# Hybrid transformer layer: gated-delta and softmax attention mixer with gated feed-forward

A Trainium2 kernel in Tile, and a series of changes to it. Each change is traced through the code, then its result is given.

The kernel runs one layer in phases: modulation and early head projections, key/value/query projections for attention, attention woven with other projections, a gated delta scan, the output projection and a gated feed-forward part. Most large products split each fp32 operand into a high and a low F32R part, and `mm3` sums three matmuls into one PSUM bank; the ScalarE and VectorE move results back to SBUF. Tile pools open and close phase by phase, so a later pool takes the bytes of a closed one, and DRAM tiles such as `atd` or `tdr` carry data between phases. Tile's dependency tracking orders the engines, while `pinned[0]` keeps chosen TensorE instructions in program order. Inside a tag whose slots are all held, a new tile gets its slot when an earlier tile's last use, read or write, is done.

## The inputs

The reference program's inputs, by name, type and shape:

~~~text
x: float32 [1, 512, 1024]
c: float32 [1, 1024]
ctx: float32 [1, 256, 1024]
c_ctx: float32 [1024]
w_mod: float32 [1, 1024, 6144]
b_mod: float32 [1, 6144]
w_in: float32 [1, 1024, 7712]
q_norm_w: float32 [1, 128]
k_norm_w: float32 [1, 128]
conv_qkv_w: float32 [1, 3, 3072]
a_log: float32 [1, 2, 8]
dt_bias: float32 [1, 2, 8]
gdn_norm_w: float32 [1, 128]
w_pa: float32 [1, 1024, 1024]
w_pd: float32 [1, 1024, 1024]
w_out: float32 [1, 1024, 1024]
w_up: float32 [1, 1024, 5632]
ffn_conv_w: float32 [1, 3, 5632]
ffn_conv_b: float32 [1, 5632]
w_down: float32 [1, 2816, 1024]
final_norm_w: float32 [1024]
~~~

## The kernel

This version passes the check below. Parts that the changes do not touch are left out, as marked.

~~~python
from contextlib import ExitStack
import concourse.bass as bass
import concourse.tile as tile
from concourse import mybir
F32 = mybir.dt.float32
F32R = mybir.dt.float32r
AF = mybir.ActivationFunctionType
ALU = mybir.AluOpType
AX = mybir.AxisListType
PSUM = bass.MemoryType.PSUM
DRAM = bass.MemoryType.DRAM
P = 128
D = 1024
KT = 8
NL = 512
NCX = 256
NA = NL + NCX
DFF = 2816
NFF = DFF // P
EPS = 1e-6
HD = 128
NH = 8
NP = 4
BIG = 1e30
NG, NX = 4, 1
NRM = "dve"
SOLVE = 2500000
POPS = (1, 3, 5, 7)
CHUNK, WK, W0, W1, RI, RS, RO = 1, 24, 66, 0, 3.0, 2.8, 2.0
RI0 = 2.4
NB = 6 - NX
POOLW = 0
KV = 10
GN = ''
FKS = '4466'
ORD = 'd4 g0 x0 x1 x2 x3 m0 x4 x5 x6 x7 x8 a1 x9 x10 x11 y0 b1 p0 m1 y1 p1 g2 p2 m2 y2 p3 g3 q4 m3 y3 r4 p5 p6 p7'
RK = 1.0
HB = 2
WS = [1.0, 1.0, 1.0]
WY = [2.0, 2.4, 0.8, 0.8, 1.0, 2.4]
TG = 1
WHB = 3
PMB = 1
XV, YV = 4, 0
NS = 2
MPA, MPD = .25, .14
DA = '203242'
DAT = [(int(DA[i]), int(DA[i + 1])) for i in range(0, len(DA), 2)]
KPIN, LAG, FQ = 1, 3, 0
LPIN = 1
LORD = 'w0 w1 x0 x1 x2 w2 w3 h0 h1 w4 w5 w6 w7'
WB = 6
P0 = 1
GL = 4
UH = 3
OH = 3
D0, D1 = 4, 10
U0, U1 = 2, 5
RW = 10
AKP = 18
SPOOL = [int(c) for c in '123']
AP2 = 7
PIN = 1
RA = .6
F0, F1, F2, F3 = 3, 1, 1, 1
HCO, QO = 16, 16
AQ, AK, AM, AR = 24, 10, 32, 10
C_ID, C_ONE, C_MS, C_MI, C_TRI = 0, 128, 256, 512, 768
C_COS, C_SIN, C_END = 1024, 1536, 2048
S_BMOD, S_CW, S_FW, S_FB, S_GNW, S_FNW, S_C, S_END = 0, 48, 120, 252, 296, 297, 305, 321
R_QW, R_QS, R_KW, R_KS, R_A, R_DT, R_C, R_END = 0, 128, 256, 384, 512, 528, 544, 1568
def hybrid_layer_body(tc, x, ctxt, xT, consts, cols, rows, w_mod1, w_mod2, w_av, w_aq, w_cm, w_pa, w_pd, w_out,
                      w_up, w_down, outT, dbg=None):
    nc = tc.nc
    V, A, G, SP = nc.vector, nc.scalar, nc.gpsimd, nc.sync
    pinned = [False]
    class Ordered:
        def matmul(self, *a, **k):
            i = nc.tensor.matmul(*a, **k)
            return tc.keep_in_program_order(i) if pinned[0] else i
        def transpose(self, *a, **k):
            i = nc.tensor.transpose(*a, **k)
            return tc.keep_in_program_order(i) if pinned[0] else i
    T = Ordered()
# ... lines 85 to 90 left out
    def dump(name, ap):
        if dbg is not None and name in dbg:
            SP.dma_start(dbg[name], ap)
    def tt(out, a, b, op, eng=None):
        (eng or V).tensor_tensor(out=out, in0=a, in1=b, op=op)
    def ts(out, a, s1, op0, s2=None, op1=None, eng=None):
        if op1 is None:
            (eng or V).tensor_scalar(out=out, in0=a, scalar1=s1, scalar2=None, op0=op0)
        else:
            (eng or V).tensor_scalar(out=out, in0=a, scalar1=s1, scalar2=s2, op0=op0, op1=op1)
    def stt(out, a, s, b, op0, op1):
        V.scalar_tensor_tensor(out=out, in0=a, scalar=s, in1=b, op0=op0, op1=op1)
    def act(out, a, f=AF.Copy, **kw):
        A.activation(out, a, f, **kw)
    def split(hi, lo, src):
        act(hi, src)
        tt(lo, src, hi, ALU.subtract)
    def mm3(ps, wh, wl, xh, xl, k, n):
        T.matmul(ps, wh, xh, start=(k == 0), stop=False)
        T.matmul(ps, wh, xl, start=False, stop=False)
        T.matmul(ps, wl, xh, start=False, stop=(k == n - 1))
    def mm(ps, a, b, start=True, stop=True):
        T.matmul(ps, a, b, start=start, stop=stop)
    with es:
        cp = es.enter_context(tc.tile_pool(name="cp", bufs=1))
        dp = es.enter_context(tc.tile_pool(name="dp", bufs=1, space=DRAM))
        ws = es.enter_context(tc.tile_pool(name="ws", bufs=2))
        ps_es = ExitStack()
        mmp = ps_es.enter_context(tc.tile_pool(name="mmp", bufs=2, space=PSUM, side="right", reuse_waits="tile"))
        xps = ps_es.enter_context(tc.tile_pool(name="xps", bufs=NX, space=PSUM, side="right", reuse_waits="tile"))
        def first():
            return tc.high_priority(offset=2000000)
        def sooner():
            return tc.high_priority(offset=3000000)
        def solver():
            return tc.high_priority(offset=SOLVE)
        def early():
            return tc.high_priority(offset=1000000)
        cr = es.enter_context(tc.tile_pool(name="cr", bufs=1, side="right"))
        cst = cr.tile([P, C_TRI], F32, name="cst")
# ... lines 131 to 136 left out
        cpad = cp.tile([P, S_END + 128], F32, name="col")
# ... lines 138 to 142 left out
        mhalf = cp.tile([P, 32], F32, name="mhalf")
# ... lines 144 to 149 left out
        mod = cr.tile([P, 48], F32, name="mod")
        modc = cp.tile([P, 16], F32, name="modc")
# ... lines 152 to 155 left out
        def two(pool, k, by, name):
            t = pool.tile([P, 2 * k * NL + 64], F32R, align_bytes=512, name=name)
            return [t[:, by // 4 + i * k * NL:by // 4 + (i + 1) * k * NL].rearrange("p (k n) -> p k n", n=NL) for i in range(2)]
        def transpose(out, in_):
            T.transpose(out, in_, ident)
        def mbank():
            return mmp.tile([P, 512], F32, name="mb", tag="mm")
        def m2bank():
            return mmp2.tile([P, 512], F32, name="mc", tag="mc")
        def xbank():
            return xps.tile([P, 4, P], F32, name="xb", tag="x")
        flat = lambda t: t.rearrange("p a b -> p (a b)")
        def load_w(src, nk=KT, pool=None, bufs=OH, n=None):
            raw = ws.tile([P, 1024], F32, name="wraw", tag="wraw", bufs=2)
            hi = (pool or ws).tile([P, 1024], F32R, name="whi", tag="whi", bufs=bufs if pool else 3)
            lo = (pool or ws).tile([P, 1024], F32R, name="wlo", tag="wlo", bufs=bufs if pool else 3)
            n = n or nk * P
            with first() if pool is None else ExitStack():
                SP.dma_start(raw[:, 0:n], src)
                act(hi[:, 0:n], raw[:, 0:n])
                tt(lo[:, 0:n], raw[:, 0:n], hi[:, 0:n], ALU.subtract, G if pinned[0] and POOLW else V)
            return hi, lo
# ... lines 178 to 182 left out
        tdr = [dp.tile([P, NL], F32, name=f"tdr{i}") for i in range(2 * KT)]
        gdr = [dp.tile([P, NL], F32, name=f"gdr{i}") for i in range(NH)]
        gamdr = dp.tile([96, P], F32, name="gamdr")
        kTd = [dp.tile([P, NA], F32, name=f"kTd{i}") for i in range(NH)]
        qTd = [dp.tile([P, NL], F32, name=f"qTd{i}") for i in range(NH)]
        ktd = [dp.tile([P, NA], F32, name=f"ktd{i}") for i in range(NH)]
        vtd = [dp.tile([P, NA], F32, name=f"vtd{i}") for i in range(NH)]
        szd = [dp.tile([P, NL], F32, name=f"szd{i}") for i in range(NH)]
        atd = [dp.tile([P, NL], F32, name=f"atd{i}") for i in range(NH)]
        beta = cr.tile([P, 96], F32, name="beta")
        gam = cr.tile([P, 96], F32, name="gam")
        ngam = cp.tile([P, 96], F32, name="ngam")
        eg = cp.tile([P, 96], F32, name="eg")
        kdec = cp.tile([P, 96], F32, name="kdec")
        hks = [(cp if i else cr).tile([P, 6], F32, name=f"hk{i}") for i in range(NH)]
        glast = cp.tile([P, 96], F32, name="glast")
        qsc = [cp.tile([P, 8], F32, name=f"qsc{i}") for i in range(4)]
        rkk = [cp.tile([P, 6], F32, name=f"rkk{i}") for i in range(NH)]
        rkq = [cp.tile([P, 4], F32, name=f"rkq{i}") for i in range(NH)]
        hx_es = ExitStack()
        hxp = hx_es.enter_context(tc.tile_pool(name="hxp", bufs=1, side="right"))
        hxH = hxp.tile([P, KT, NL], F32R, name="hxH")
        hxL = Pairs()
        hx_pair = lambda dt: hxp.tile([P, 2, NL], dt, name="hxL", tag="hxL", bufs=KT // 2)
        st_es = ExitStack()
        stp = st_es.enter_context(tc.tile_pool(name="stp", bufs=1, side="right", reuse_waits="tile"))
        hc_es = ExitStack()
        hcp = hc_es.enter_context(tc.tile_pool(name="hcp", bufs=1, side="right"))
        hcH = hcp.tile([P, KT, NCX], F32R, name="hcH")
        hcL = Pairs()
        hc_pair = lambda dt: hcp.tile([P, 2, NCX], dt, name="hcL", tag="hcL", bufs=KT // 2)
        def cbuf():
            return stp.tile([P, NA], F32, name="co", tag="co", bufs=3)
# ... lines 216 to 236 left out
        def conv_proj(tile_idx, out, with_ctx):
# ... lines 238 to 240 left out
            t1 = stp.tile([P, NA], F32, name="t1", tag="t1", bufs=2)
# ... lines 242 to 246 left out
        def tokens(h, part, src):
            n = 4 if part == 0 else 6
            if part != 2:
                kss = stp.tile([P, 6], F32, name="gkss", tag="gkss", bufs=2)
            if part != 0:
                o = cbuf()
            def piece(c0, m):
                pb = xbank()
                for i in range(m):
# ... lines 256 to 281 left out
        late, tick, age, chunk = [], [0], [AK], [CHUNK]
        def defer(fn, age):
            late.append((tick[0] + age, fn))
        def flush(n=99):
# ... lines 286 to 296 left out
        def z_proj(h):
            ps = mbank()
            yield from gemm_steps(ps, load_w(w_cm[24 + h]), hxH, hxL)
            with first():
                tz = stp.tile([P, 512], F32, name="tz", tag="t1", bufs=2)
# ... lines 302 to 305 left out
        def gate_proj(c, pool=None):
            ps = mbank()
            yield from gemm_steps(ps, load_w(w_cm[32 + c]), hxH, hxL)
            with first():
                o = pool.tile([P, NL], F32, name="go", tag="gt", bufs=2) if pool else cbuf()
                act(o[:, 0:NL], ps, AF.Tanh, scale=0.5)
                SP.dma_start(tdr[c], o[:, 0:NL])
        def late_mods():
            cw = lmp[0].tile([P, D], F32, name="cw")
            ms = lmp[0].tile([P, 32], F32, name="ms")
            def row():
                return lmp[0].tile([P, D], F32, name="wl", tag="wl", bufs=2)
            SP.dma_start(cw, rows[R_C:R_END].partition_broadcast(P))
            th = row()
            act(th, cw, AF.Tanh, scale=0.5)
            stt(cw, th, 1.0, cw, ALU.add, ALU.mult)
            yield
            for j in range(24):
                wl = row()
                SP.dma_start(wl, w_mod2[j])
                tc.keep_in_program_order(V.scalar_tensor_tensor(out=wl, in0=wl, scalar=0.5, in1=cw, op0=ALU.mult, op1=ALU.mult,
                                                                accum_out=ms[:, j:j + 1]))
                if j % 8 == 7:
                    tt(mod[:, 9 + j:17 + j], ms[:, j - 7:j + 1], col[:, S_BMOD + 9 + j:S_BMOD + 17 + j], ALU.add)
                yield
        def gate_mods(pool, fs):
            two_rows = lambda: fs.tile([P, 2, D], F32, name="wl2", tag="ot")
            cw = pool.tile([P, D], F32, name="cw2")
            ms = pool.tile([P, 8], F32, name="ms2")
            SP.dma_start(cw, rows[R_C:R_END].partition_broadcast(P))
            th = two_rows()
            act(th[:, 0], cw, AF.Tanh, scale=0.5)
            stt(cw, th[:, 0], 1.0, cw, ALU.add, ALU.mult)
            yield
            for j in range(0, 8, 2):
                wl = two_rows()
                SP.dma_start(wl, w_mod2[24 + j:26 + j].rearrange("j p d -> p j d"))
                yield
                for i in range(2):
                    tc.keep_in_program_order(V.scalar_tensor_tensor(out=wl[:, i], in0=wl[:, i], scalar=0.5, in1=cw, op0=ALU.mult,
                                                                    op1=ALU.mult, accum_out=ms[:, j + i:j + i + 1]))
                yield
            tt(mod[:, 40:48], ms, col[:, S_BMOD + 40:S_BMOD + 48], ALU.add)
        lm_es, lmp, mods, mcount = ExitStack(), [], late_mods(), [0.0]
        def more_mods(rate):
            mcount[0] += rate
            while mcount[0] >= 1:
                mcount[0] -= 1
                next(mods, None)
# ... lines 355 to 359 left out
        tbp = tb_es.enter_context(tc.tile_pool(name="tbp", bufs=1, side="right"))
        tabs = tbp.tile([P, 2, 512], F32, name="tabs")
        wrow = tbp.tile([P, 512], F32, name="wrow")
        m1_es = ExitStack()
        with m1_es:
            m1 = m1_es.enter_context(tc.tile_pool(name="m1", bufs=1))
            mps = m1_es.enter_context(tc.tile_pool(name="mps", bufs=NB, space=PSUM))
# ... lines 367 to 373 left out
            for op in LORD.split():
                i = int(op[1])
                with sooner():
                    if op[0] == "w":
                        wms.append(m1.tile([P, 4, 512], F32, name="wm", tag="in", bufs=WB))
                        ordered_load(wms[i], w_mod1[i // 2, i % 2])
                    elif op[0] == "h":
                        h, part = order[i]
                        raw = ws.tile([P, 1024], F32, name="wraw", tag="wraw", bufs=2)
                        ordered_load(raw, w_cm[8 * part + h])
                    else:
                        xs.append(m1.tile([P, 2, D], F32, name="xs", tag="in", bufs=WB))
                        ordered_load(xs[i], x[:, 2 * i - 2:2 * i, :] if i else ctxt)
                if op[0] == "h":
                    with first():
                        hi, lo = (m1.tile([P, 1024], F32R, name=n, tag=n, bufs=NS) for n in ("whi", "wlo"))
# ... lines 390 to 395 left out
            cs = m1.tile([P, 16], F32, name="cs")
# ... lines 397 to 399 left out
            cs4 = m1.tile([P, KT, 4], F32R, name="cs4")
            split(cs4[:, :, 0:2], cs4[:, :, 2:4], cs.rearrange("p (k two) -> p k two", two=2))
            ss = m1.tile([P, 6], F32, name="ss")
            rs = m1.tile([P, 6], F32, name="rs")
# ... lines 404 to 412 left out
            def gemv(nb, k0=0, k1=KT):
                if k0 == 0:
                    mpm[nb] = mps.tile([P, 512], F32, name="pm", tag="pm", bufs=PMB)[0:4]
                ps = mpm[nb]
                for k in range(k0, k1):
# ... lines 418 to 421 left out
                    if j == 0:
                        wmh = m1.tile([P, 2, 512], F32R, name="wmh", tag="wmh", bufs=WHB)
                        wml = m1.tile([P, 2, 512], F32R, name="wml", tag="wml", bufs=WHB)
# ... lines 425 to 428 left out
                if k1 == KT:
                    mrows[nb] = m1.tile([4, 512], F32, name="mrow", tag="mrow", bufs=2)
                    act(mrows[nb], ps)
            def mod_cols(nb, mrow):
# ... lines 433 to 437 left out
                for j, md in enumerate((mod, modc)):
                    tt(m2(md, 0)[:, :, ks], p4[:, :, :, j], m2(col, S_BMOD)[:, :, ks], ALU.add)
                    tt(m2(md, 0)[:, :, ks], p4[:, :, :, 2 + j], m2(md, 0)[:, :, ks], ALU.add)
            sides = ((hxH, hxL, mod, hx_pair), (hcH, hcL, modc, hc_pair))
            stash = [[pair(F32) for _ in range(KT // 2)] for pair in (hx_pair, hc_pair)]
            hcp.tile([P, HCO], F32, name="hco")
            def x_cols(j):
                i, kp = j // 4, j % 4
                dst = stash[1][kp] if i == 0 else stash[0][kp][:, :, 256 * i - 256:256 * i]
                pt = mps.tile([P, 2, 256], F32, name="pt", tag="pt", bufs=NB - PMB - NS)
                for a in range(2):
                    for t in range(2):
                        transpose(pt[:, a, t * P:(t + 1) * P], xs[i][:, t, wsl(2 * kp + a)])
                if j % 2 or j < XV:
                    act(dst, pt)
                else:
                    V.tensor_copy(dst, pt)
            def modulate(kp):
                for (hh, hl, md, pair), st in zip(sides, stash):
                    n = hh.shape[2]
                    hfs = []
                    for a in range(2):
                        k = 2 * kp + a
                        hf = m1.tile([P, n], F32, name="hf", tag="hf%d" % n, bufs=HB)
                        if n == NL or YV:
                            ts(hf, st[kp][:, a, :], md[:, 8 + k:9 + k], ALU.mult, md[:, k:k + 1], ALU.add,
                               G if YV == 2 and n < NL else V)
                        else:
                            act(hf, st[kp][:, a, :], AF.Identity, scale=md[:, 8 + k:9 + k], bias=md[:, k:k + 1])
                        hfs.append(hf)
                    hl.append(pair(F32R))
                    for a in range(2):
                        split(hh[:, 2 * kp + a, :], hl[kp][:, a, :], hfs[a])
            hps = []
            def early_proj(k, heads=slice(0, NS)):
                if not hps:
                    for _ in range(NS):
                        hps.append((mbank(), mps.tile([P, NCX], F32, name="pc", tag="pc", bufs=NS)))
                for (ps, pc), (hi, lo) in list(zip(hps, hw))[heads]:
                    mm3(pc, hi[:, wsl(k)], lo[:, wsl(k)], hcH[:, k, :], hcL[:, k, :], k, KT)
                    mm3(ps, hi[:, wsl(k)], lo[:, wsl(k)], hxH[:, k, :], hxL[:, k, :], k, KT)
            pinned[0] = True
            mrows, mpm = {}, {}
            wz = hxH[:, 5, :]
            V.memset(wz.bitcast(F32), 0.0)
            def warm(n):
                pz = mps.tile([P, 512], F32, name="pt", tag="pt", bufs=NB - PMB - NS)
                for i in range(4 * n):
                    mm(pz, wz[:, 0:P], wz)
            def step(what, i):
# ... lines 488 to 505 left out
                elif what in "qr":
                    early_proj(i, slice(0, 1) if what == "q" else slice(1, NS))
                else:
                    early_proj(i)
            for op in ORD.split():
                step(op[0], int(op[1:]))
            pinned[0] = False
            for (h, part), (ps, pc) in zip(order[:NS], hps):
                o = cbuf()
                t1 = stp.tile([P, NA], F32, name="t1", tag="t1", bufs=2)
# ... lines 516 to 522 left out
        def decays(g1):
            rowt = g1.tile([P, 32], F32, name="rowt")
            SP.dma_start(rowt, rows[R_A:R_C].partition_broadcast(P))
            trt = g1.tile([P, 2, P], F32, name="trt")
            SP.dma_start(flat(trt), consts[:, C_TRI:C_COS])
            tri = (trt[:, 0, :], trt[:, 1, :])
            psc = g1.tile([P, 6, 32], F32, name="psc")
            yield psc
            da = g1.tile([P, 96], F32, name="da")
            e1 = g1.tile([P, 96], F32, name="e1")
            s1 = g1.tile([P, 96], F32, name="s1")
            s2 = g1.tile([P, 96], F32, name="s2")
            pl = g1.tile([P, 96], F32, name="pl")
            v4 = lambda t: t.rearrange("p (d h c) -> p d h c", d=2, h=8)
            for d in range(2):
                act(v4(beta)[:, d], psc[:, :, d * 8:d * 8 + 8].rearrange("p c h -> p h c"), AF.Tanh, scale=0.5)
                tt(v4(da)[:, d], psc[:, :, 16 + d * 8:24 + d * 8].rearrange("p c h -> p h c"),
                   rowt[:, 16 + d * 8:24 + d * 8].unsqueeze(2).to_broadcast([P, 8, 6]), ALU.add)
            ts(beta, beta, 1.0, ALU.add, 0.5, ALU.mult)
            act(rowt[:, 0:16], rowt[:, 0:16], AF.Exp)
            act(e1, da, AF.Abs)
            act(e1, e1, AF.Exp, scale=-1.0)
            ts(s1, e1, 2.0, ALU.add)
            V.reciprocal(s1, s1)
            tt(s1, s1, e1, ALU.mult)
            tt(s2, s1, s1, ALU.mult)
            ts(pl, s2, 1.0 / 15, ALU.mult)
            for c in (13, 11, 9, 7, 5, 3):
                stt(pl, pl, 1.0 / c, s2, ALU.add, ALU.mult)
            stt(pl, pl, 1.0, s1, ALU.add, ALU.mult)
            ts(pl, pl, 2.0, ALU.mult)
            stt(da, da, 0.0, pl, ALU.max, ALU.add)
            for d in range(2):
                tt(v4(da)[:, d], v4(da)[:, d], rowt[:, d * 8:d * 8 + 8].unsqueeze(2).to_broadcast([P, 8, 6]), ALU.mult)
            ts(da, da, -1.0, ALU.mult)
            dump("la", da)
            dump("beta", beta)
            yield
            pg = mbank()
            mm(pg[:, 0:48], tri[0], da[:, 0:48])
            mm(pg[:, 48:96], tri[1], da[:, 48:96])
            mm(pg[:, 128:224], ones, da)
            V.tensor_copy(gam, pg[:, 0:96])
            ts(ngam, gam, -1.0, ALU.mult)
            act(eg, gam, AF.Exp)
            tt(kdec, pg[:, 128:224], gam, ALU.subtract)
            act(kdec, kdec, AF.Exp)
            act(glast, pg[:, 128:224], AF.Exp)
            yield
            pgt = xbank()[0:96, 0, :]
            T.transpose(pgt, gam, ident)
            gsb = g1.tile([96, P], F32, name="gsb")
            V.tensor_copy(gsb, pgt)
            SP.dma_start(gamdr, gsb)
        at_es = ExitStack()
        ap_ = at_es.enter_context(tc.tile_pool(name="ap", bufs=1))
        KH = ap_.tile([P, 2, NA], F32R, name="KH")
        KL = ap_.tile([P, 2, NA], F32R, name="KL")
        VH = ap_.tile([P, 6, 256], F32R, name="VH")
        VL = ap_.tile([P, 6, 256], F32R, name="VL")
        ap_.tile([P, QO], F32, name="qo")
        QH = [ap_.tile([P, 2, NL], F32R, name=f"QH{i}") for i in range(4)]
        QL = [ap_.tile([P, 2, NL], F32R, name=f"QL{i}") for i in range(4)]
        kv_es = ExitStack()
        with kv_es:
            kvp = kv_es.enter_context(tc.tile_pool(name="kvp", bufs=1, reuse_waits="tile"))
            kps = kv_es.enter_context(tc.tile_pool(name="kps", bufs=1, space=PSUM, reuse_waits="tile"))
            qA = kvp.tile([P, 512], F32, name="qA")
            qB = kvp.tile([P, 512], F32, name="qB")
            kA = kvp.tile([P, 512], F32, name="kA")
            kB = kvp.tile([P, 512], F32, name="kB")
# ... lines 594 to 604 left out
            def columns(blk, t, qt, pt=None):
                if pt is None:
                    pt = kps.tile([P, 2, P], F32, name="pt", tag="pt", bufs=2)
                for j in range(2):
                    transpose(pt[:, j, :], qt[:, j * 128:j * 128 + 128])
                ts_ = slice(t * P, t * P + P)
                hi, lo = (KH, KL) if blk == 0 else (QH[blk - 2], QL[blk - 2])
                split(hi[:, :, ts_], lo[:, :, ts_], pt)
            pend, dec = [], decays(kvp)
            pinned[0] = KPIN
            psc = next(dec)
            for blk in range(6):
                if blk == 1:
# ... lines 618 to 621 left out
                for t in range(6 if blk < 2 else 4):
                    pq = kps.tile([P, 288], F32, name="pq", tag="pq", bufs=NB - 2)[:, 0:wn]
# ... lines 624 to 626 left out
                    for k in range(KT):
# ... lines 628 to 630 left out
                        T.matmul(pq, xl[:, k, sl], hi[:, wsl], start=False, stop=False)
                        T.matmul(pq, xh[:, k, sl], lo[:, wsl], start=False, stop=(k == KT - 1))
                    if len(pend) >= LAG:
                        columns(*pend.pop(0))
                    if (blk, t) in DAT:
                        next(dec, None)
                    if blk == 1:
                        split(VH[:, t, :], VL[:, t, :], pq[:, 0:256])
                        V.tensor_copy(psc[:, t, :], pq[:, 256:288])
                        continue
                    qt = ap_.tile([P, 256], F32, name="qt", tag="qt", bufs=LAG + 1)
                    tmp = kvp.tile([P, 256], F32, name="qtmp", tag="qtmp", bufs=2)
                    if blk == 0:
                        ss = kvp.tile([P, 2], F32, name="kss", tag="kss", bufs=2)
                        rk = kvp.tile([P, 2], F32, name="rk", tag="rk", bufs=2)
# ... lines 646 to 666 left out
            for i in range(FQ):
                next(fillA, None)
            pinned[0] = False
        tb_es.close()
        with at_es:
            at2 = at_es.enter_context(tc.tile_pool(name="at2", bufs=1, reuse_waits="tile"))
            aps = at_es.enter_context(tc.tile_pool(name="aps", bufs=1, space=PSUM, reuse_waits="tile"))
            def scores(h, t):
                sl = slice(t * P, t * P + P)
                pS = aps.tile([P, 1024], F32, name="pS", tag="pS")
                for (c0, n) in ((0, 512), (512, 256)):
                    o, kh, kl = pS[:, c0:c0 + n], KH[:, h // 4, c0:c0 + n], KL[:, h // 4, c0:c0 + n]
                    T.matmul(o, QH[h // 2][:, h % 2, sl], kh, start=True, stop=False)
                    T.matmul(o, QH[h // 2][:, h % 2, sl], kl, start=False, stop=False)
                    T.matmul(o, QL[h // 2][:, h % 2, sl], kh, start=False, stop=True)
                return pS
            def abank():
                return aps.tile([P, 512], F32, name="ab", tag="ab", bufs=NB - 2)
            hold = {}
            def norm(pm, r):
                if NRM == "act":
                    act(pm, pm, AF.Copy, scale=r)
                else:
                    ts(pm, pm, r, ALU.mult, eng=G if NRM == "pool" else V)
            def probs(h, t, pm):
                if t == 0:
                    hold["ao"] = at2.tile([P, NL], F32, name="ao", tag="ao", bufs=2)
                if t % 2 == 0:
                    hold["PH"] = at2.tile([P, 6, 256], F32R, name="PH", tag="PH", bufs=2)
                    hold["PL"] = at2.tile([P, 6, 256], F32R, name="PL", tag="PL", bufs=2)
                ao, PH, PL = hold["ao"], hold["PH"], hold["PL"]
                sl = slice((t % 2) * P, (t % 2) * P + P)
                for (k0, n) in ((0, 4), (4, 2)):
                    pt = abank()
                    for i in range(n):
                        transpose(pt[:, i * P:(i + 1) * P], pm[:, (k0 + i) * 128:(k0 + i + 1) * 128])
                    split(PH[:, k0:k0 + n, sl], PL[:, k0:k0 + n, sl], v3(pt[:, 0:n * P]))
                def values():
                    po = abank()[:, 0:256]
                    vs = slice((h // 4) * 128, (h // 4) * 128 + 128)
                    for i in range(6):
                        T.matmul(po, VH[:, i, vs], PH[:, i, :], start=(i == 0), stop=False)
                        T.matmul(po, VH[:, i, vs], PL[:, i, :], start=False, stop=False)
                        T.matmul(po, VL[:, i, vs], PH[:, i, :], start=False, stop=(i == 5))
                    act(ao[:, (t // 2) * 256:(t // 2) * 256 + 256], po)
                    if t == 3:
                        SP.dma_start(atd[h], ao)
                return values if t % 2 == 1 else None
            def softmax(h, t, pS):
                mx = at2.tile([P, 4], F32, name="mx", tag="mx", bufs=4)
                pm = at2.tile([P, NA], F32, name="pm", tag="pm", bufs=3)
                sc = qsc[h // 2][:, 2 * t + h % 2:2 * t + h % 2 + 1]
                with sooner():
                    V.tensor_reduce(out=mx[:, 0:1], in_=pS[:, 0:NA], axis=AX.X, op=ALU.max)
                    stt(mx[:, 1:2], mx[:, 0:1], -1.0, sc, ALU.mult, ALU.mult)
                    act(pm, pS[:, 0:NA], AF.Exp, scale=sc, bias=mx[:, 1:2], accum_out=mx[:, 2:3])
                with first():
                    V.reciprocal(mx[:, 3:4], mx[:, 2:3])
                    norm(pm, mx[:, 3:4])
                return pm
            def attend():
                U = 4 * NH
                at = lambda u: (u // 4, u % 4)
                pS, pms, pv = scores(0, 0), {}, None
                yield F0
                for u in range(U + 2):
                    if u < U:
                        pms[u] = softmax(*at(u), pS)
                    if u + 1 < U:
                        pS = scores(*at(u + 1))
                    yield F1
                    if pend:
                        columns(*pend.pop(0), xbank()[:, 0:2, :])
                    nxt = None
                    if 0 < u <= U:
                        nxt = probs(*at(u - 1), pms.pop(u - 1))
                    yield F2
                    if pv is not None:
                        pv()
                    yield F3
                    pv = nxt
# ... lines 748 to 756 left out
        gq = ge.enter_context(tc.tile_pool(name="gq", bufs=1, reuse_waits="tile"))
        gps = ge.enter_context(tc.tile_pool(name="gps", bufs=NG, space=PSUM))
        gks = ge.enter_context(tc.tile_pool(name="gks", bufs=1, space=PSUM))
        with early():
            Y1 = gq.tile([P, 12, 32], F32, name="Y1")
            Y2 = [gq.tile([P, 6, 64], F32, name=f"Y2_{hh}") for hh in range(2)]
            TTm = gq.tile([P, 2, 12, P], F32, name="TTm")
            Tm = gq.tile([P, 12, 64], F32, name="Tm")
            for t in (TTm, Tm):
                G.memset(t, 0.0)
            gwh = gq.tile([P, 1], F32, name="gwh")
            ts(gwh, col[:, S_GNW:S_GNW + 1], 0.5, ALU.mult)
        def pbank():
            return gps.tile([P, 4, P], F32, name="pb", tag="pb")
        rqh = lambda p, hh: rkq[2 * p + hh]
        def gdn_prep(p, eng=G):
            kT = gq.tile([P, 2, NA], F32, name="kT", align_bytes=2048, tag="kT", bufs=2)
            for hh in range(2):
                SP.dma_start(kT[:, hh, :], kTd[2 * p + hh])
            g = gq.tile([P, 32], F32, name="g", tag="g", bufs=2)
            gT = gq.tile([P, 32], F32, name="gT", tag="gT", bufs=2)
# ... lines 778 to 785 left out
            NN = gq.tile([P, 12, P], F32, name="NN", align_bytes=2048, tag="NN", bufs=2)
            for hh in range(2):
                u = slice(6 * hh, 6 * hh + 6)
                Gb = gq.tile([P, 6, P], F32, name="Gb", tag="Gb", bufs=1)
                for d, D in ((0, NN[:, u, :]), (1, Gb)):
                    r0 = d * 48 + p * 12 + hh * 6
                    SP.dma_start(D.rearrange("p a b -> p (a b)"),
# ... lines 793 to 798 left out
        def gdn_solve(pre, eng):
            kT, gT, NN = pre
            for hh in range(2):
                for (c0, n) in ((0, 4), (4, 2)):
                    pb = gks.tile([P, 4, P], F32, name="pk", tag="pk")
# ... lines 804 to 810 left out
            with solver():
                q4 = lambda nm: gq.tile([P, 32, 32], F32, name=nm, align_bytes=2048, tag="q4", bufs=3)
                C = q4("C")
# ... lines 814 to 818 left out
                X = q4("X")
                V.transpose(flat(X), flat(C))
                tt(X, X, gT.unsqueeze(2).to_broadcast([P, 32, 32]), ALU.mult)
                R = q4("R")
                G.memset(R, 0.0)
                G.memset(flat(R)[:, 0:1024:33], 1.0)
                if True:
                    for j in range(31):
                        m, n = 31 - j, j + 1
                        prod = gq.tile([P, 272], F32, name="prod", tag="prod")
# ... lines 829 to 833 left out
        def gdn_solved(pre, keep, part=None):
            put = tc.keep_in_program_order if keep else lambda i: i
            with solver():
# ... lines 837 to 839 left out
                if part != 0:
                    R = pre.pop()
                    pre += [gq.tile([P, 32, 32], F32, name=nm, align_bytes=2048, tag="q4", bufs=3) for nm in ("o_tr", "o_nt")]
                    for o, r in zip(pre[3:], (R, R.rearrange("p i k -> p k i"))):
                        put(V.transpose(o.rearrange("p u s -> p s u"), r))
        def gdn_inv(p, pre):
# ... lines 846 to 848 left out
            AB = ((0, 0, 1), (1, 1, 0), (0, 2, 3), (1, 3, 2))
            TOP = ((0, 1), (3, 2))
            HV = ((slice(0, 64), slice(64, 128)), (slice(64, 128), slice(0, 64)))
            us = (slice(0, 12), slice(12, 24))
            TT, TN = (o_tr, o_nt), (o_nt, o_tr)
# ... lines 854 to 898 left out
        def gdn_load(p):
            qT = gpool[0].tile([P, 2, NL], F32, name="qT", tag="qT", bufs=1)
            ktok = gpool[0].tile([P, 12, P], F32, name="ktok", tag="ktok")
            vtok = gpool[0].tile([P, 12, P], F32, name="vtok", tag="vtok")
# ... lines 903 to 908 left out
        def gdn_scan(p, pre, seqs, nxt):
            kT = pre[0]
            qT, ktok, vtok = seqs
            S = [None, None]
# ... lines 913 to 915 left out
            def decay_mask(c):
                M2 = gpool[0].tile([P, 2, 2, P], F32, name="M2", tag="M2", bufs=4)
# ... lines 918 to 925 left out
            def intra(c):
                M2 = masks[c]
                pb = gks.tile([P, 4, P], F32, name="pqk", tag="pk")
# ... lines 929 to 935 left out
            for st in range(6):
                lat = st >= 2
                if st == 2:
                    oacc = gpool[0].tile([P, 2, 4, P], F32, name="oacc", tag="oacc")
# ... lines 940 to 948 left out
                for d in range(2):
                    c = seq[d][st]
                    if S[d] is not None:
                        r = gpool[0].tile([P, 2, P], F32, name="r", tag="r", bufs=2)
# ... lines 953 to 965 left out
                for d in range(2):
                    c = seq[d][st]
                    if st < 5:
                        dk = gpool[0].tile([P, 2, P], F32, name="dk", tag="dk", bufs=2)
# ... lines 970 to 973 left out
                    if lat:
                        dl = gpool[0].tile([P, 2, P], F32, name="dl", tag="dl", bufs=6)
# ... lines 976 to 979 left out
                    if st < 5:
# ... lines 981 to 983 left out
                        Sn = gpool[0].tile([P, 2, P], F32, name="S", tag="S", bufs=4)
# ... lines 985 to 1006 left out
                if st >= 4:
                    for d in range(2):
                        c = seq[d][st]
                        PT = PTs[c]
# ... lines 1011 to 1016 left out
        def gdn_out(p):
            oacc = hold[p]
            oss = gpool[0].tile([P, 8], F32, name="oss", tag="oss", bufs=2)
            for i in range(8):
                junk = gpool[0].tile([P, 2, P], F32, name="gjunk", tag="dk", bufs=2)[:, 0, :]
                act(junk, oacc[:, i // 4, i % 4, :], AF.Square, accum_out=oss[:, i:i + 1])
            f = gpool[0].tile([P, 8], F32, name="f", tag="f", bufs=2)
# ... lines 1024 to 1032 left out
            for hh in range(2):
                sz = gpool[0].tile([P, NL], F32, name="sz", tag="sz", bufs=2)
# ... lines 1035 to 1045 left out
        def gsplit(h):
            if h % 2 == 0:
                if h < 4:
                    ts_ = [gq.tile([P, 32, 32], F32R, name="g_s", align_bytes=2048, tag="q4", bufs=3) for _ in range(2 if h == 0 else 1)]
                    if h == 2:
                        ts_.append(gq.tile([P, 12, P], F32R, name="g_n", align_bytes=2048, tag="NN", bufs=2))
                elif h == 4:
                    ts_ = [gq.tile([P, 12, P], F32R, name="g_n", align_bytes=2048, tag="NN", bufs=2),
                           gq.tile([P, 2, NA], F32R, name="g_k", align_bytes=2048, tag="kT", bufs=2)]
                else:
                    ts_ = [gq.tile([P, 2, NA], F32R, name="g_k", align_bytes=2048, tag="kT", bufs=2)]
                    ls = [gpool[0].tile([P, 2, 2, P], F32R, name="g_m", tag="M2", bufs=4) for _ in range(2)]
# ... lines 1058 to 1063 left out
        def gdn_reload():
            yield from gdn_out(2)
            for h in range(4):
                sz = gpool[0].tile([P, NL], F32, name="sz", tag="sz", bufs=2)
# ... lines 1068 to 1070 left out
        def run(g):
            for _ in g:
                pass
# ... lines 1074 to 1077 left out
        def filler():
# ... lines 1079 to 1081 left out
            gpool.append(ge.enter_context(tc.tile_pool(name="gp", bufs=1, reuse_waits="tile")))
# ... lines 1083 to 1092 left out
            atA = pas_es.enter_context(tc.tile_pool(name="atA", bufs=1, reuse_waits="tile"))
            atn = [None] * NH
            def load_at(pool, h0):
                if h0:
                    H, L = two(pool, 4, 192, "at4")
                else:
                    t = pool.tile([P, 8, NL], F32R, align_bytes=2048, name="at0")
                    H, L = t[:, 0:4], t[:, 4:8]
                for i in range(4):
                    gt = atA.tile([P, NL], F32, name="gt", tag="gt", bufs=2)
# ... lines 1103 to 1109 left out
            lmp.append(lm_es.enter_context(tc.tile_pool(name="lm", bufs=1, side="right", reuse_waits="tile")))
            next(mods)
            atB = pas_es.enter_context(tc.tile_pool(name="atB", bufs=1, side="right", reuse_waits="tile"))
            load_at(atB, 4)
            def finish_pa(c, pa):
                ga = atA.tile([P, 512], F32, name="ga", tag="gt", bufs=2)
# ... lines 1116 to 1124 left out
            yp = y_es.enter_context(tc.tile_pool(name="yp", bufs=1, side="right", reuse_waits="tile"))
            yt.extend(two(yp, KT, 192, "y2"))
            def finish_pd(c, pd):
                yH, yL = yt
                gd = yp.tile([P, 512], F32, name="gd", tag="gd", bufs=2)
                SP.dma_start(gd, tdr[KT + c])
                ga = yp.tile([P, 512], F32, name="ga", tag="ga", bufs=2)
# ... lines 1132 to 1209 left out
        mmp2 = es.enter_context(tc.tile_pool(name="mmp2", bufs=8, space=PSUM, reuse_waits="tile"))
        x1p = es.enter_context(tc.tile_pool(name="x1p", bufs=1, reuse_waits="tile"))
        x1 = [x1p.tile([P, NL], F32, name=f"x1_{c}") for c in range(KT)]
        for c in range(KT):
            SP.dma_start(x1[c], xT[:, c, :])
        with ExitStack() as fe:
            fs = fe.enter_context(tc.tile_pool(name="fs", bufs=1, reuse_waits="tile"))
            HT = NL // 2
            half = lambda i: slice(i * HT, i * HT + HT)
            acc = [fs.tile([P, HT], F32, name=f"acc{i}") for i in range(2)]
            h2p = fe.enter_context(tc.tile_pool(name="h2p", bufs=1, reuse_waits="tile"))
            h2H, h2L = two(h2p, KT, 192, "h2")
            def add_sq(c, i):
                sq = fs.tile([P, HT], F32, name="sq", tag="sq", bufs=2)
                act(sq, x1[c][:, half(i)], AF.Square)
                if c == 0:
                    V.tensor_copy(acc[i], sq)
                elif c < KT - 1:
                    tt(acc[i], acc[i], sq, ALU.add)
                return sq
            def token_sums(i, last):
# ... lines 1231 to 1234 left out
                rc = fs.tile([P, 2], F32, name="rc", tag="rc", bufs=2)
                rsqrt(rc, pv[:, 0:2], 1.0 / D, EPS)
                return rc
            def token_rows(rc):
                pr = m2bank()[:, 0:HT]
                for t in range(2):
                    dg = fs.tile([P, P], F32, name="dg", tag="dg", bufs=2)
                    ts(dg, ident, rc[:, t:t + 1], ALU.mult)
                    mm(pr[:, t * P:(t + 1) * P], ones, dg)
                return pr
            def normed(i, pr):
                for c in range(KT):
                    t = fs.tile([P, HT], F32, name="t2", tag="t2", bufs=3)
                    stt(t, x1[c][:, half(i)], mod[:, 32 + c:33 + c], pr, ALU.mult, ALU.mult)
                    act(h2H[:, c, half(i)], t, AF.Identity, bias=mod[:, 24 + c:25 + c])
                    stt(h2L[:, c, half(i)], t, mod[:, 24 + c:25 + c], h2H[:, c, half(i)], ALU.add, ALU.subtract)
            def out_proj(c, w, cols):
                po = m2bank()[:, cols]
                for k in range(KT):
                    ks = slice(k * P, k * P + P)
                    mm3(po, w[0][:, ks], w[1][:, ks], yt[0][:, k, cols], yt[1][:, k, cols], k, KT)
                with first():
                    stt(x1[c][:, cols], po, mod[:, 16 + c:17 + c], x1[c][:, cols], ALU.mult, ALU.add)
            oe = ExitStack()
            wop = oe.enter_context(tc.tile_pool(name="wop", bufs=1, side="right", reuse_waits="tile"))
# ... lines 1260 to 1282 left out
            fp = fe.enter_context(tc.tile_pool(name="fp", bufs=1, side="right", reuse_waits="tile"))
            aH, aL = two(fp, NFF, 192, "a2")
            ups = [h * NFF + j for j in range(NFF) for h in range(2)]
            banks = {}
            def up(ci, w, cols, ks=range(KT)):
                if ci not in banks:
                    banks[ci] = m2bank()
                for k in ks:
                    sl = slice(k * P, k * P + P)
                    mm3(banks[ci][:, cols], w[0][:, sl], w[1][:, sl], h2H[:, k, cols], h2L[:, k, cols], k, KT)
            uu = []
            def up_finish(ci):
                ps = banks.pop(ci)
                u = fp.tile([P, NL], F32, name="u", tag="u", bufs=3)
                fw = col[:, S_FW + 3 * ci:S_FW + 3 * ci + 3]
                act(u, ps, AF.Identity, scale=fw[:, 1:2], bias=col[:, S_FB + ci:S_FB + ci + 1])
                stt(u[:, 1:NL], ps[:, 0:NL - 1], fw[:, 0:1], u[:, 1:NL], ALU.mult, ALU.add)
                stt(u[:, 0:NL - 1], ps[:, 1:NL], fw[:, 2:3], u[:, 0:NL - 1], ALU.mult, ALU.add)
                uu.append(u)
                if len(uu) == 2:
                    g_, v_ = uu
                    act(g_, g_, AF.Silu)
                    tt(g_, g_, v_, ALU.mult)
                    j = ci - NFF
                    split(aH[:, j, :], aL[:, j, :], g_)
                    uu.clear()
            ws_ = [load_w(w_up[ci]) for ci in ups[:UH]]
            for i in range(2):
                for k in range(KT):
# ... lines 1312 to 1316 left out
                    if i == 0 and k == U1:
                        with first():
                            normed(1, token_rows(rc))
            for ci in ups[:UH]:
                up_finish(ci)
            gates = gate_mods(fp, fs)
            for ci in ups[UH:]:
                up(ci, load_w(w_up[ci]), slice(0, NL))
                up_finish(ci)
                if ci % 2:
                    next(gates, None)
            for _ in gates:
                pass
            pinned[0] = False
            fnw = lambda c: col[:, S_FNW + c:S_FNW + c + 1]
            DK = ((0, 8), (8, 8), (16, 6))
            def down(po, cols, ws_, at=lambda k: None):
                for (k0, n), w in zip(DK, ws_):
                    for k in range(n):
# ... lines 1336 to 1343 left out
            def emit(i, pr):
                h = half(i)
                ot = fs.tile([P, 2, D], F32, name="ot", tag="ot").rearrange("p a (b n) -> p (a b) n", n=HT)
                for j in (KT - 1, *range(KT - 1)):
                    if j == KT - 1:
                        stt(ot[:, j, :], x1[j][:, h], fnw(j), pr, ALU.mult, ALU.mult)
                    else:
                        tt(ot[:, j, :], x1[j][:, h], pr, ALU.mult)
                for (c0, n) in ((KT - 1, 1), (0, 3), (3, 2), (5, 2)):
                    SP.dma_start(outT[c0:c0 + n, :, h].rearrange("c p n -> p c n"), ot[:, c0:c0 + n, :])
# ... lines 1354 to 1375 left out
_OUT = (KT, P, NL)
# ... lines 1377 to 1425 left out
_ORDER = ["x", "ctxt", "xT", "consts", "cols", "rows", "w_mod1", "w_mod2", "w_av", "w_aq", "w_cm", "w_pa", "w_pd",
          "w_out", "w_up", "w_down"]
def kernel(**inputs):
# ... lines 1429 to 1434 left out
    for name in _ORDER:
        arr = arrays[name]
        feed[f"in_{name}_dram"] = arr
        args.append(nc.dram_tensor(f"in_{name}_dram", arr.shape, mybir.dt.from_np(arr.dtype), kind="ExternalInput").ap())
    out = nc.dram_tensor("out_0_dram", _OUT, F32, kind="ExternalOutput").ap()
# ... lines 1440 to 1445 left out
~~~

## The check

Each version is built for the chip and then run in the instruction-level simulator with its race detector on. The run must end, and the outputs must be finite and agree with the reference within bounds. A version can fail by a data race (a PSUM bank conflict among them), a semaphore race, a deadlock, NaN or inf, wrong values, a read of memory that it has not written, or a refusal by the build. The simulator fills memory that was never written with NaN and refuses most reads of bytes that still belong to an earlier tile. Tile gives a tile its slot at its first write; tiles of one tag take their slots in the order in which the code first writes them, while other ready work may be reordered; a deadlock over slots is found when the kernel is built.

## Change 1, to the kernel above

~~~diff
--- before.py
+++ after.py
@@ -33,7 +33,7 @@
 KV = 10
 GN = ''
 FKS = '4466'
-ORD = 'd4 g0 x0 x1 x2 x3 m0 x4 x5 x6 x7 x8 a1 x9 x10 x11 y0 b1 p0 m1 y1 p1 g2 p2 m2 y2 p3 g3 q4 m3 y3 r4 p5 p6 p7'
+ORD = 'd4 g0 x0 x1 x2 x3 m0 x4 x5 x6 x7 x8 x9 x10 x11 y0 g1 p0 m1 y1 p1 g2 p2 m2 y2 p3 g3 p4 m3 y3 p5 p6 p7'
 RK = 1.0
 HB = 2
 WS = [1.0, 1.0, 1.0]
@@ -469,11 +469,11 @@
                     for a in range(2):
                         split(hh[:, 2 * kp + a, :], hl[kp][:, a, :], hfs[a])
             hps = []
-            def early_proj(k, heads=slice(0, NS)):
+            def early_proj(k):
                 if not hps:
                     for _ in range(NS):
                         hps.append((mbank(), mps.tile([P, NCX], F32, name="pc", tag="pc", bufs=NS)))
-                for (ps, pc), (hi, lo) in list(zip(hps, hw))[heads]:
+                for (ps, pc), (hi, lo) in zip(hps, hw):
                     mm3(pc, hi[:, wsl(k)], lo[:, wsl(k)], hcH[:, k, :], hcL[:, k, :], k, KT)
                     mm3(ps, hi[:, wsl(k)], lo[:, wsl(k)], hxH[:, k, :], hxL[:, k, :], k, KT)
             pinned[0] = True
@@ -503,8 +503,6 @@
                 elif what == "y":
                     with first():
                         modulate(i)
-                elif what in "qr":
-                    early_proj(i, slice(0, 1) if what == "q" else slice(1, NS))
                 else:
                     early_proj(i)
             for op in ORD.split():
@@ -638,7 +636,7 @@
                         split(VH[:, t, :], VL[:, t, :], pq[:, 0:256])
                         V.tensor_copy(psc[:, t, :], pq[:, 256:288])
                         continue
-                    qt = ap_.tile([P, 256], F32, name="qt", tag="qt", bufs=LAG + 1)
+                    qt = kvp.tile([P, 256], F32, name="qt", tag="qt", bufs=LAG + 1)
                     tmp = kvp.tile([P, 256], F32, name="qtmp", tag="qtmp", bufs=2)
                     if blk == 0:
                         ss = kvp.tile([P, 2], F32, name="kss", tag="kss", bufs=2)
@@ -666,6 +664,8 @@
             chunk[0] = 1
             for i in range(FQ):
                 next(fillA, None)
+            while pend:
+                columns(*pend.pop(0))
             pinned[0] = False
         tb_es.close()
         with at_es:
~~~

The change runs the second `gemv` whole after the last `x` step, issues `early_proj` for all heads at once, moves `qt` from `ap_` to `kvp`, and empties `pend` at the end of the `kv` block. Two things are to be checked: whether every `qt` is read by `columns` before `kvp` closes, and whether the new `ORD` lets tiles of tags `in` and `pm` get their slots without a cycle.

A step pops one entry when `len(pend) >= LAG`, with `LAG` 3, before it makes its own `qt`. Blocks 0 and 2 to 5 make 6 + 16 = 22 tiles, and three entries remain after the last step. The added `while pend:` stands inside `with kv_es:`, so their transposes are traced while `kvp` and the `pt` slots of `kps` are open. At most three tiles are queued on `LAG + 1` = 4 slots, so a fifth `qt` waits only on one already popped. Every `qt` is read in time, `QH[3]` is full, and `if pend:` in `attend` finds nothing.

Tag `in` has `WB` = 6 slots, first taken by w0 w1 x0 x1 x2 w2; w3 to w7 wait. Step g0 frees w0 and w1, and x0 to x11 free three more, five slots for five loads, all ahead of g1.

`pm` has one slot. Each `gemv` ends with `act(mrows[nb], ps)`, so the slot that g1 needs is given up by g0's evacuation, which comes earlier. p4 follows y2, which makes k = 4 and 5, and each k from 0 to 7 accumulates once. No wait points forward.

Verdict: it passes the check.

Result: the version passed the check.

## Change 2, on top of change 1

~~~diff
--- before.py
+++ after.py
@@ -43,7 +43,7 @@
 PMB = 1
 XV, YV = 4, 0
 NS = 2
-MPA, MPD = .25, .14
+MPA, MPD, MPO = .25, .14, .25
 DA = '203242'
 DAT = [(int(DA[i]), int(DA[i + 1])) for i in range(0, len(DA), 2)]
 KPIN, LAG, FQ = 1, 3, 0
@@ -63,7 +63,6 @@
 PIN = 1
 RA = .6
 F0, F1, F2, F3 = 3, 1, 1, 1
-HCO, QO = 16, 16
 AQ, AK, AM, AR = 24, 10, 32, 10
 C_ID, C_ONE, C_MS, C_MI, C_TRI = 0, 128, 256, 512, 768
 C_COS, C_SIN, C_END = 1024, 1536, 2048
@@ -320,7 +319,7 @@
             act(th, cw, AF.Tanh, scale=0.5)
             stt(cw, th, 1.0, cw, ALU.add, ALU.mult)
             yield
-            for j in range(24):
+            for j in range(32):
                 wl = row()
                 SP.dma_start(wl, w_mod2[j])
                 tc.keep_in_program_order(V.scalar_tensor_tensor(out=wl, in0=wl, scalar=0.5, in1=cw, op0=ALU.mult, op1=ALU.mult,
@@ -328,24 +327,6 @@
                 if j % 8 == 7:
                     tt(mod[:, 9 + j:17 + j], ms[:, j - 7:j + 1], col[:, S_BMOD + 9 + j:S_BMOD + 17 + j], ALU.add)
                 yield
-        def gate_mods(pool, fs):
-            two_rows = lambda: fs.tile([P, 2, D], F32, name="wl2", tag="ot")
-            cw = pool.tile([P, D], F32, name="cw2")
-            ms = pool.tile([P, 8], F32, name="ms2")
-            SP.dma_start(cw, rows[R_C:R_END].partition_broadcast(P))
-            th = two_rows()
-            act(th[:, 0], cw, AF.Tanh, scale=0.5)
-            stt(cw, th[:, 0], 1.0, cw, ALU.add, ALU.mult)
-            yield
-            for j in range(0, 8, 2):
-                wl = two_rows()
-                SP.dma_start(wl, w_mod2[24 + j:26 + j].rearrange("j p d -> p j d"))
-                yield
-                for i in range(2):
-                    tc.keep_in_program_order(V.scalar_tensor_tensor(out=wl[:, i], in0=wl[:, i], scalar=0.5, in1=cw, op0=ALU.mult,
-                                                                    op1=ALU.mult, accum_out=ms[:, j + i:j + i + 1]))
-                yield
-            tt(mod[:, 40:48], ms, col[:, S_BMOD + 40:S_BMOD + 48], ALU.add)
         lm_es, lmp, mods, mcount = ExitStack(), [], late_mods(), [0.0]
         def more_mods(rate):
             mcount[0] += rate
@@ -440,7 +421,6 @@
                     tt(m2(md, 0)[:, :, ks], p4[:, :, :, 2 + j], m2(md, 0)[:, :, ks], ALU.add)
             sides = ((hxH, hxL, mod, hx_pair), (hcH, hcL, modc, hc_pair))
             stash = [[pair(F32) for _ in range(KT // 2)] for pair in (hx_pair, hc_pair)]
-            hcp.tile([P, HCO], F32, name="hco")
             def x_cols(j):
                 i, kp = j // 4, j % 4
                 dst = stash[1][kp] if i == 0 else stash[0][kp][:, :, 256 * i - 256:256 * i]
@@ -578,7 +558,6 @@
         KL = ap_.tile([P, 2, NA], F32R, name="KL")
         VH = ap_.tile([P, 6, 256], F32R, name="VH")
         VL = ap_.tile([P, 6, 256], F32R, name="VL")
-        ap_.tile([P, QO], F32, name="qo")
         QH = [ap_.tile([P, 2, NL], F32R, name=f"QH{i}") for i in range(4)]
         QL = [ap_.tile([P, 2, NL], F32R, name=f"QL{i}") for i in range(4)]
         kv_es = ExitStack()
@@ -600,9 +579,8 @@
                         o5 = tmp[:, h * 128:h * 128 + 128].rearrange("p (a two f) -> p a two f", two=2, f=32)
                         tt(o5[:, :, hf, :], s5[:, :, 1 - hf, :], b4[:, :, hf, :], ALU.mult)
                 tt(out, out, tmp, ALU.add)
-            def columns(blk, t, qt, pt=None):
-                if pt is None:
-                    pt = kps.tile([P, 2, P], F32, name="pt", tag="pt", bufs=2)
+            def columns(blk, t, qt):
+                pt = kps.tile([P, 2, P], F32, name="pt", tag="pt", bufs=2)
                 for j in range(2):
                     transpose(pt[:, j, :], qt[:, j * 128:j * 128 + 128])
                 ts_ = slice(t * P, t * P + P)
@@ -636,7 +614,7 @@
                         split(VH[:, t, :], VL[:, t, :], pq[:, 0:256])
                         V.tensor_copy(psc[:, t, :], pq[:, 256:288])
                         continue
-                    qt = kvp.tile([P, 256], F32, name="qt", tag="qt", bufs=LAG + 1)
+                    qt = ap_.tile([P, 256], F32, name="qt", tag="qt", bufs=LAG + 1)
                     tmp = kvp.tile([P, 256], F32, name="qtmp", tag="qtmp", bufs=2)
                     if blk == 0:
                         ss = kvp.tile([P, 2], F32, name="kss", tag="kss", bufs=2)
@@ -664,8 +642,6 @@
             chunk[0] = 1
             for i in range(FQ):
                 next(fillA, None)
-            while pend:
-                columns(*pend.pop(0))
             pinned[0] = False
         tb_es.close()
         with at_es:
@@ -735,8 +711,6 @@
                     if u + 1 < U:
                         pS = scores(*at(u + 1))
                     yield F1
-                    if pend:
-                        columns(*pend.pop(0), xbank()[:, 0:2, :])
                     nxt = None
                     if 0 < u <= U:
                         nxt = probs(*at(u - 1), pms.pop(u - 1))
@@ -1253,6 +1227,7 @@
                 for k in range(KT):
                     ks = slice(k * P, k * P + P)
                     mm3(po, w[0][:, ks], w[1][:, ks], yt[0][:, k, cols], yt[1][:, k, cols], k, KT)
+                    more_mods(MPO)
                 with first():
                     stt(x1[c][:, cols], po, mod[:, 16 + c:17 + c], x1[c][:, cols], ALU.mult, ALU.add)
             oe = ExitStack()
@@ -1319,14 +1294,9 @@
                             normed(1, token_rows(rc))
             for ci in ups[:UH]:
                 up_finish(ci)
-            gates = gate_mods(fp, fs)
             for ci in ups[UH:]:
                 up(ci, load_w(w_up[ci]), slice(0, NL))
                 up_finish(ci)
-                if ci % 2:
-                    next(gates, None)
-            for _ in gates:
-                pass
             pinned[0] = False
             fnw = lambda c: col[:, S_FNW + c:S_FNW + c + 1]
             DK = ((0, 8), (8, 8), (16, 6))
@@ -1343,7 +1313,7 @@
                     return add_sq(c, i)
             def emit(i, pr):
                 h = half(i)
-                ot = fs.tile([P, 2, D], F32, name="ot", tag="ot").rearrange("p a (b n) -> p (a b) n", n=HT)
+                ot = fs.tile([P, KT, HT], F32, name="ot", tag="ot")
                 for j in (KT - 1, *range(KT - 1)):
                     if j == KT - 1:
                         stt(ot[:, j, :], x1[j][:, h], fnw(j), pr, ALU.mult, ALU.mult)
~~~

The change replaces `gate_mods` by eight more rows in `late_mods`, advanced from `out_proj`, returns `qt` to `ap_`, and removes both places that empty `pend` after the block loop, with `hco` and `qo`. Two things are to be checked: whether `late_mods` writes `mod[:, 40:48]` before its readers and while `lm` is open, and whether `columns` fills all of `QH` and `QL` before `scores` reads them.

`late_mods` now runs j to 31. Its `ms` has 32 columns, and at j = 31 the `tt` writes `mod[:, 40:48]`, the range the removed generator wrote. `out_proj` adds `MPO` = .25 for each of 8 k, two rows per call. Where `lm` closes is among the lines left out, but the indices fit, and none of these instructions touches `QH` or `QL`.

`columns` is now called at one place, under `if len(pend) >= LAG`, with `LAG` 3, before the step's own `qt` is made. From block 2, t = 1 on, each step pops one entry and queues one, so after (5, 3) the entries (5, 1), (5, 2) and (5, 3) remain, and no later line pops them. Block 5 fills `QH[blk - 2]` = `QH[3]`, so its columns 128 to 511 and those of `QL[3]` are never written.

`scores(6, 0)` reads columns 0 to 127, which (5, 0) wrote. `scores(6, 1)` reads `QH[h // 2][:, h % 2, sl]` at 128 to 255. `ap_` opened where `m1` closed, so those bytes still belong to an earlier tile of `m1`. A chip would compute scores from its stale contents.

Verdict: it reads memory that it has not written, or goes out of bounds.

Result: the version read memory that it had not written, or went out of bounds.

~~~text
RuntimeError: Attempt to read data for sbuf tensor QH3_723 (id: 137) accessed memory that's potentially conflicting with
  - wm_243 (line 359, 
~~~

## Change 3, on top of change 1

~~~diff
--- before.py
+++ after.py
@@ -636,7 +636,7 @@
                         split(VH[:, t, :], VL[:, t, :], pq[:, 0:256])
                         V.tensor_copy(psc[:, t, :], pq[:, 256:288])
                         continue
-                    qt = kvp.tile([P, 256], F32, name="qt", tag="qt", bufs=LAG + 1)
+                    qt = ap_.tile([P, 256], F32, name="qt", tag="qt", bufs=LAG + 1)
                     tmp = kvp.tile([P, 256], F32, name="qtmp", tag="qtmp", bufs=2)
                     if blk == 0:
                         ss = kvp.tile([P, 2], F32, name="kss", tag="kss", bufs=2)
@@ -664,8 +664,6 @@
             chunk[0] = 1
             for i in range(FQ):
                 next(fillA, None)
-            while pend:
-                columns(*pend.pop(0))
             pinned[0] = False
         tb_es.close()
         with at_es:
@@ -1323,10 +1321,6 @@
             for ci in ups[UH:]:
                 up(ci, load_w(w_up[ci]), slice(0, NL))
                 up_finish(ci)
-                if ci % 2:
-                    next(gates, None)
-            for _ in gates:
-                pass
             pinned[0] = False
             fnw = lambda c: col[:, S_FNW + c:S_FNW + c + 1]
             DK = ((0, 8), (8, 8), (16, 6))
@@ -1343,7 +1337,7 @@
                     return add_sq(c, i)
             def emit(i, pr):
                 h = half(i)
-                ot = fs.tile([P, 2, D], F32, name="ot", tag="ot").rearrange("p a (b n) -> p (a b) n", n=HT)
+                ot = fs.tile([P, KT, HT], F32, name="ot", tag="ot")
                 for j in (KT - 1, *range(KT - 1)):
                     if j == KT - 1:
                         stt(ot[:, j, :], x1[j][:, h], fnw(j), pr, ALU.mult, ALU.mult)
~~~

The change returns `qt` to `ap_`, drops the loop that empties `pend` in the `kv` block, removes the calls that advance `gates`, and gives `ot` its final shape directly. Two things are to be checked: whether the entries left in `pend` pass through `columns` in `attend` before `scores` reads their `QH` and `QL`, and whether `mod[:, 40:48]` is written before it is read.

With `LAG` 3, three entries, (5, 1) to (5, 3), remain in `pend` after the block loop. `attend` still calls `columns(*pend.pop(0), xbank()[:, 0:2, :])` once per u, so they are split into `QH[3]` and `QL[3]` at u = 0, 1 and 2. Head 6 starts with `scores(*at(24))`, traced in u = 23. `qt` now lives in `ap_`, which `at_es` holds open through that loop. This place holds.

`mod` has 48 columns. `late_mods` runs j to 23 and writes at j = 7, 15 and 23: columns 16:24, 24:32 and 32:40. Columns 40:48 are written by the last line of `gate_mods`, `tt(mod[:, 40:48], ms, ...)`. `gates = gate_mods(fp, fs)` only builds a generator, and its body starts at the first `next`. Both lines that advanced it are gone, so neither its loads nor that `tt` is ever traced.

The new `ot` shape is harmless: 8 × 256 equals 2 × 1024. The feed-forward gate in `mod[:, 40:48]`, whose reader is among the lines left out, is then read uninitialized; a chip would scale by leftover SBUF bytes.

Verdict: it reads memory that it has not written, or goes out of bounds.

Result: the version read memory that it had not written, or went out of bounds.

~~~text
RuntimeError: Attempt to read data for sbuf tensor mod_84 (id: 9) accessed memory that's uninitialized
~~~
